# A change to a kernel

A Trainium2 kernel in raw Bass. Each change is traced through the code before it is run; then its result is given, and at the end why.

## The inputs

From the reference program:

~~~python
D_MODEL = 1024
BATCH = 1
SEQ = 128
DEPTH = 2
DEC_BATCH = 1
DEC_SEQ = 512
PAST_LEN = 128
GRID_W = 64
HGRN_HEADS = 8
HGRN_DK = 128
HGRN_DV = 128
HGRN_WIDTH = HGRN_HEADS * HGRN_DK
HGRN_CHUNK = 64
ATTN_HEADS = 16
KV_HEADS = 4
HEAD_DIM = 64
ATTN_WIDTH = ATTN_HEADS * HEAD_DIM
KV_WIDTH = KV_HEADS * HEAD_DIM
Q_BLOCK = 128
ATTN_SCALE = HEAD_DIM ** -0.5
ROPE_THETA = 10000.0
PEER_HEADS = 8
PEER_KEY_DIM = 256
PEER_HALF = PEER_KEY_DIM // 2
N_KEYS = 128
N_EXPERTS = N_KEYS * N_KEYS
PEER_TOPK = 16
PEER_BLOCK = 128
DEEPNORM_ALPHA = (2 * DEPTH) ** 0.25
DEEPNORM_BETA = (8 * DEPTH) ** -0.25
EPS = 1e-6
IN_SIZES = (HGRN_WIDTH, HGRN_WIDTH, HGRN_WIDTH, HGRN_WIDTH, HGRN_WIDTH, ATTN_WIDTH, KV_WIDTH, KV_WIDTH, D_MODEL, D_MODEL)
IN_COLS = sum(IN_SIZES)
IN_OFFSETS = tuple(np.cumsum(IN_SIZES)[:-1].tolist())
kernel_name = 'hybrid_hgrn2_gqa_peer_diffusion_step'
_drawn_inputs = setup_inputs
def setup_inputs(seed: int = 0) -> dict:
    key = jax.random.key(seed)
    ks = jax.random.split(key, 26)
    def nrm(k, shape, s):
        return jax.random.normal(k, shape, jnp.float32) * s
    D = D_MODEL
    return {
        'x_prompt': nrm(ks[0], (BATCH, SEQ, D), 1.0),
        'x_sample': nrm(ks[1], (DEC_BATCH, DEC_SEQ, D), 1.0),
        'cache_attn_k': nrm(ks[2], (DEC_BATCH, DEPTH, PAST_LEN, KV_HEADS, HEAD_DIM), 1.0),
        'cache_attn_v': nrm(ks[3], (DEC_BATCH, DEPTH, PAST_LEN, KV_HEADS, HEAD_DIM), 1.0),
        'state_hgrn': nrm(ks[4], (DEC_BATCH, DEPTH, 2, HGRN_HEADS, HGRN_DK, HGRN_DV), 0.5),
        'c': nrm(ks[5], (DEC_BATCH, D), 1.0),
        'c_ctx': nrm(ks[6], (D,), 1.0),
        'w_mod': nrm(ks[7], (DEPTH, D, 6 * D), 0.5 * D ** -0.5),
        'b_mod': nrm(ks[8], (DEPTH, 6 * D), 0.02),
        'w_in': nrm(ks[9], (DEPTH, D, IN_COLS), D ** -0.5),
        'hgrn_lb_logits': nrm(ks[10], (2, DEPTH, HGRN_WIDTH), 0.1),
        'hgrn_norm_g': 1.0 + nrm(ks[11], (DEPTH, HGRN_DV), 0.02),
        'q_norm_g': 1.0 + nrm(ks[12], (DEPTH, HEAD_DIM), 0.02),
        'k_norm_g': 1.0 + nrm(ks[13], (DEPTH, HEAD_DIM), 0.02),
        'w_branch_rec': nrm(ks[14], (DEPTH, HGRN_WIDTH, D), HGRN_WIDTH ** -0.5),
        'w_branch_att': nrm(ks[15], (DEPTH, ATTN_WIDTH, D), ATTN_WIDTH ** -0.5),
        'w_out': nrm(ks[16], (DEPTH, D, D), DEEPNORM_BETA * D ** -0.5),
        'ln1_g': 1.0 + nrm(ks[17], (DEPTH, D), 0.02),
        'ln1_b': nrm(ks[18], (DEPTH, D), 0.02),
        'ln2_g': 1.0 + nrm(ks[19], (DEPTH, D), 0.02),
        'ln2_b': nrm(ks[20], (DEPTH, D), 0.02),
        'peer_w_query': nrm(ks[21], (DEPTH, D, PEER_HEADS * PEER_KEY_DIM), D ** -0.5),
        'peer_sub_keys': nrm(ks[22], (DEPTH, PEER_HEADS, 2, N_KEYS, PEER_HALF), PEER_HALF ** -0.5),
        'peer_u': nrm(ks[23], (DEPTH, N_EXPERTS, D), D ** -0.5),
        'peer_v': nrm(ks[24], (DEPTH, N_EXPERTS, D), DEEPNORM_BETA),
    }
def setup_inputs(seed=0):
    import zlib
    import numpy as np
    out = dict(_drawn_inputs(seed))
    spreads = {}
    factors = {'cache_attn_k': 8.0,
     'cache_attn_v': 8.0,
     'state_hgrn': 8.0,
     'hgrn_norm_g': 8.0,
     'q_norm_g': 8.0,
     'k_norm_g': 7.553}
    for name, (base, spread) in spreads.items():
        noise = np.random.default_rng([zlib.crc32(name.encode()), seed]).standard_normal(out[name].shape)
        drawn = base * np.exp(spread * noise) if base else spread * noise
        out[name] = __import__('jax').numpy.asarray(drawn.astype(out[name].dtype))
    for name, factor in factors.items():
        out[name] = (out[name] * factor).astype(out[name].dtype)
    return out
~~~

## The kernel

This version passes the check below. Parts that the changes do not touch are left out, as marked.

~~~python
from contextlib import ExitStack
import numpy as np
import concourse.bass as bass
from concourse import mybir
F32 = mybir.dt.float32
U32 = mybir.dt.uint32
U8 = mybir.dt.uint8
ALU = mybir.AluOpType
ACT = mybir.ActivationFunctionType
AX = mybir.AxisListType
P = 128
DEPTH = 2
D = 1024
KD = D // P
NT = 5
T = NT * P
LAT = T - P
HALF = T // 2
HEADS = 8
KV = 4
HD = 64
QH = 16
GROUP = QH // KV
GRID_W = 64
PEER_H = 8
TOPK = 16
SLOTS = PEER_H * TOPK
NKEYS = 128
N_EXPERTS = NKEYS * NKEYS
CB = 512
ALPHA = float((2 * DEPTH) ** 0.25)
EPS = 1e-6
SCALE = HD ** -0.5
LOG_FLOOR = 2.0 ** -62
LEVELS = [64, 32, 16, 8, 4, 2, 1]
NL = len(LEVELS)
ROWS = 8
B_MOD, B_GATE, B_HEAD, B_KV, B_Q, B_MIX, B_OUT, B_SK, B_PQ = 0, 12, 14, 22, 23, 25, 33, 35, 36
NB = 40
SH1, SC1, G1, SH2, SC2, G2 = range(6)
def build(nc, ins, outs):
    with ExitStack() as ctx:
        def sb(name, shape, dt=F32):
            return ctx.enter_context(nc.sbuf_tensor(name, shape, dt))
        def sem(name):
            return ctx.enter_context(nc.semaphore(name))
        x = sb("x", [P, NT, D])
        ring = sb("ring", [P, 2, KD, CB])
        ident = sb("ident", [P, P])
# ... lines 50 to 60 left out
        omlb = sb("omlb", [P, DEPTH * 2 * HEADS])
        small = sb("small", [P, 256])
        layer_base = sb("layer_base", [P, 1])
        hT = sb("hT", [P, KD, T])
        late = sb("late", [P, 8192])
        arena = sb("arena", [P, 23900])
        banks = ctx.enter_context(nc.psum_tensor("banks", [P, 8, 512], F32))
        def pair(b, n=T):
            return banks[:, b:b + 2, :].rearrange("p a n -> p (a n)")[:, 0:n]
        def halves(b):
            return banks[:, b:b + 2, 0:HALF]
        class Region:
            def __init__(self, base, at=0):
                self.base, self.at = base, at
            def take(self, n):
                self.at += n
                assert self.at <= self.base.shape[1], (self.at, self.base.shape)
                return self.base[:, self.at - n:self.at]
        def r3(ap, b):
            return ap.rearrange("p (a b) -> p a b", b=b)
        sgate = r3(arena[:, 0:5120], D)
        orecT = r3(arena[:, 5120:10240], T)
        reg = Region(arena, 10240)
# ... lines 84 to 88 left out
        E = [reg.take(T) for _ in range(2)]
        X = [reg.take(T) for _ in range(2)]
# ... lines 91 to 93 left out
        S = [r3(reg2.take(4 * P), P) for _ in range(2)]
# ... lines 95 to 99 left out
        reg = Region(arena, 10240)
        qkv = r3(reg.take(NT * 1536), 1536)
        KT = r3(reg.take(2 * 768), 768)
# ... lines 103 to 109 left out
        PT = [r3(reg2.take(NT * LAT), LAT) for _ in range(2)]
# ... lines 111 to 113 left out
        reg = Region(arena, 15360)
# ... lines 115 to 123 left out
        h2 = r3(arena[:, 15360:20480], D)
        scores = arena[:, 0:10240].rearrange("p (t u n) -> p t u n", t=NT, n=NKEYS)
        qT = r3(arena[:, 10240:10240 + 4 * T], T)
        stage = arena[:, 10240:12288]
        work = arena[:, 12288:14336]
        reg = Region(late, 6144)
        tv = r3(reg.take(256), TOPK)
        ti = r3(reg.take(256), TOPK)
        tif = r3(reg.take(256), TOPK)
        bs, bp, bq, paf, pbf, e1, e2, av, gate = (reg.take(SLOTS) for _ in range(9))
        reg = Region(arena, 23552)
        wv, eidx, gsum = reg.take(SLOTS), reg.take(SLOTS), reg.take(PEER_H)
        idxs = reg.take(ROWS)
        hTf = hT[:, :, :].rearrange("p k t -> p (k t)")
        grow = [hTf[:, j * D:(j + 1) * D] for j in range(5)] + \
               [arena[:, 20480 + j * D:20480 + (j + 1) * D] for j in range(3)]
        acc = arena[:, 14336:15360]
# ... lines 141 to 144 left out
        w_free = [sem(f"w_free{s}") for s in range(2)]
        bank_free = [sem(f"bank_free{b}") for b in range(8)]
        to_act = [sem(f"to_act{b}") for b in range(8)]
# ... lines 148 to 155 left out
        exp_ready = [sem(f"exp_ready{b}") for b in range(2)]
        e_free = [sem(f"e_free{b}") for b in range(2)]
        x_ready = [sem(f"x_ready{b}") for b in range(2)]
        x_free = [sem(f"x_free{b}") for b in range(2)]
        kdt_ready, sc_ready, state_ready = sem("kdt_ready"), sem("sc_ready"), sem("state_ready")
        hnew_ready, hnew_sent = sem("hnew_ready"), sem("hnew_sent")
        osq_ready, ms_ready, rms_ready = sem("osq_ready"), sem("ms_ready"), sem("rms_ready")
# ... lines 163 to 166 left out
        qst_ready, qst_free, qts_ready = sem("qst_ready"), sem("qst_free"), sem("qts_ready")
        max_ready = [sem(f"max_ready{b}") for b in range(2)]
        prob_raw = [sem(f"prob_raw{b}") for b in range(2)]
        prob_ready = [sem(f"prob_ready{b}") for b in range(2)]
        prob_free = [sem(f"prob_free{b}") for b in range(2)]
        pt_ready = [sem(f"pt_ready{b}") for b in range(2)]
        pt_free = [sem(f"pt_free{b}") for b in range(2)]
        sg_ready = [sem(f"sg_ready{b}") for b in range(2)]
        sg_free = [sem(f"sg_free{b}") for b in range(2)]
        bc_ready, ln_full = sem("bc_ready"), sem("ln_full")
        var_ready, std_ready = sem("var_ready"), sem("std_ready")
        h2_ready, h2T_ready = sem("h2_ready"), sem("h2T_ready")
        sk_arrived, sk_ready, qt_ready = sem("sk_arrived"), sem("sk_ready"), sem("qt_ready")
        stage_ready, stage_free = sem("stage_ready"), sem("stage_free")
        soft_ready, softexp_ready = sem("soft_ready"), sem("softexp_ready")
        idx_ready, idx_staged = sem("idx_ready"), sem("idx_staged")
        row_full = [sem(f"row_full{j}") for j in range(ROWS)]
        row_free = [sem(f"row_free{j}") for j in range(ROWS)]
        dots_ready, gelu_ready = sem("dots_ready"), sem("gelu_ready")
        done, stored = sem("done"), sem("stored")
        def phase_barrier(eng, me):
            if me == "pool":
                for other in left:
                    eng.wait_ge(left[other], 1)
                    eng.sem_inc(left[other], -1)
                for other in left:
                    eng.drain().then_inc(enter[other], 1)
            else:
                eng.drain().then_inc(left[me], 1)
                eng.wait_ge(enter[me], 1)
                eng.sem_inc(enter[me], -1)
        INIT = 16 * 14
# ... lines 199 to 201 left out
        def _(sp):
            with sp.Fori(0, DEPTH * NB // 2) as i:
                for s in range(2):
                    sp.wait_ge(w_free[s], 1)
                    sp.sem_inc(w_free[s], -1)
                    sp.dma_start(ring[:, s].rearrange("p k n -> p (k n)"),
                                 ins["wblk"][bass.ds(2 * i + s, 1)].rearrange("a p n -> p (a n)")
                                 ).then_inc(w_full[s], 16)
            sp.wait_ge(done, 1)
            sp.dma_start(outs[0][0], x[:, 0, :]).then_inc(stored, 16)
            sp.dma_start(outs[1][0].rearrange("(t p) d -> p t d", p=P), x[:, 1:NT, :]
                         ).then_inc(stored, 16)
            sp.wait_ge(stored, 32)
        @block.gpsimd
        def _(pool):
            for s in w_free + e_free + x_free + prob_free + pt_free + sg_free + row_free + bank_free \
                    + [qst_free, stage_free]:
                pool.sem_inc(s, 1)
            pool.sem_inc(hnew_sent, 32)
            nc.gpsimd.memset(layer_base[:], 0.0)
            pool.wait_ge(init, INIT)
            with pool.Fori(0, DEPTH) as l:
# ... lines 224 to 267 left out
                with pool.Fori(0, NT) as t:
                    pool.wait_ge(idx_ready, 1)
                    pool.sem_inc(idx_ready, -1)
                    for table in ("peer_u", "peer_v"):
                        with pool.Fori(0, SLOTS // ROWS) as i:
                            for r in range(0, ROWS, ROWS // 2):
                                for j in range(r, r + ROWS // 2):
                                    pool.wait_ge(row_free[j], 1)
                                    pool.sem_inc(row_free[j], -1)
                                nc.gpsimd.tensor_copy(
                                    idxs[:, r:r + ROWS // 2].bitcast(U32),
                                    eidx[:, bass.ds(i * ROWS + r, ROWS // 2)].bitcast(U32)).then_inc(idx_staged, 1)
                                pool.wait_ge(idx_staged, 1)
                                pool.sem_inc(idx_staged, -1)
                                for j in range(r, r + ROWS // 2):
                                    nc.gpsimd.indirect_dma_start(
                                        grow[j], None, ins[table],
                                        bass.IndirectOffsetOnAxis(ap=idxs[:, j:j + 1].bitcast(U32), axis=0)
                                    ).then_inc(row_full[j], 16)
                phase_barrier(pool, "pool")
                phase_barrier(pool, "pool")
        @block.scalar
        def _(act):
# ... lines 291 to 305 left out
            def square_root(n):
                act.wait_ge(var_ready, 1)
                act.sem_inc(var_ready, -1)
                nc.scalar.activation(small[:, 0:n], small[:, 0:n], ACT.Sqrt).then_inc(std_ready, 1)
            with act.Fori(0, DEPTH) as l:
# ... lines 311 to 406 left out
                for kp in range(2):
                    with act.Fori(0, 4) as i:
                        act.wait_ge(to_act[6], 1)
                        act.sem_inc(to_act[6], -1)
                        nc.scalar.copy(qTs, pair(6)).then_inc(bank_free[6], 1)
                        act.drain().then_inc(qts_ready, 1)
                        def probs(u):
                            n = P if u % NT == 0 else T
                            act.wait_ge(max_ready[u % 2], 1)
                            act.sem_inc(max_ready[u % 2], -1)
                            act.wait_ge(prob_free[u % 2], 1)
                            act.sem_inc(prob_free[u % 2], -1)
                            nc.scalar.activation(pr[u % 2][:, 0:n], pair(2 * (u % 2), n), ACT.Exp,
                                                 bias=small[:, 128 + u % 2:129 + u % 2], scale=SCALE,
                                                 accum_out=small[:, 130 + u % 2:131 + u % 2]
                                                 ).then_inc(prob_raw[u % 2], 1)
                            act.drain().then_inc(bank_free[2 * (u % 2)], 1)
                        def evacuate(u):
# ... lines 425 to 427 left out
                            if qt == 0:
                                act.wait_ge(pt_free[half], 1)
                                act.sem_inc(pt_free[half], -1)
                                nc.scalar.copy(PTc[half], banks[:, 4, 0:P]).then_inc(bank_free[4], 1)
# ... lines 432 to 489 left out
                for c in range(2):
                    act.wait_ge(to_act[2 * c], 1)
                    act.sem_inc(to_act[2 * c], -1)
                    nc.scalar.copy(bca[:, c], pair(2 * c, D)).then_inc(bank_free[2 * c], 1)
                with act.Fori(0, NT) as t:
                    act.wait_ge(stage_free, 1)
                    act.sem_inc(stage_free, -1)
                    nc.scalar.copy(stage, arena[:, bass.ds(t * 2048, 2048)]).then_inc(stage_ready, 1)
                    act.wait_ge(soft_ready, 1)
                    act.sem_inc(soft_ready, -1)
                    nc.scalar.activation(gate, gate, ACT.Exp).then_inc(softexp_ready, 1)
                    act.wait_ge(dots_ready, 1)
                    act.sem_inc(dots_ready, -1)
                    nc.scalar.activation(av, av, ACT.Gelu).then_inc(gelu_ready, 1)
                phase_barrier(act, "act")
                square_root(NT)
                phase_barrier(act, "act")
        @block.tensor
        def _(pe):
            def project(b, s, c, rhs):
                pe.wait_ge(bank_free[b], 1)
                pe.sem_inc(bank_free[b], -1)
                for f in range(2):
                    for k in range(KD):
                        last = nc.tensor.matmul(banks[:, b + f, 0:HALF], ring[:, s, k, c:c + P],
                                                rhs[:, k, f * HALF:(f + 1) * HALF], start=k == 0, stop=k == KD - 1)
                return last
            def tokenwise(b, s, lhs, t):
                pe.wait_ge(bank_free[b], 1)
                pe.sem_inc(bank_free[b], -1)
                for k in range(KD):
                    last = nc.tensor.matmul(banks[:, b, :], lhs[:, k, t * P:(t + 1) * P], ring[:, s, k, :],
                                            start=k == 0, stop=k == KD - 1)
                return last
            def at(b, t):
                return banks[:, b + t // 4, t % 4 * P:(t % 4 + 1) * P]
            def spread(b, part, c):
                pe.wait_ge(bank_free[b], 1)
                pe.sem_inc(bank_free[b], -1)
                for k in range(KD):
                    last = nc.tensor.matmul(at(b, k), modv[:, part * 8 + k, c:c + 1].to_broadcast([P, P]),
                                            ident[:], start=True, stop=True)
                last.then_inc(to_act[b], 1)
            pe.wait_ge(init, INIT)
            pe.wait_ge(cond_ready, 1)
            with pe.Fori(0, DEPTH) as l:
# ... lines 536 to 569 left out
                with pe.Fori(0, HEADS // 2):
                    for s in range(2):
# ... lines 572 to 581 left out
                        last.then_inc(to_act[6], 1)
                        pe.drain().then_inc(w_free[s], 1)
                        for n in range(2 * NL):
                            b = 2 * (n % 2)
# ... lines 586 to 590 left out
                                xt = X[n % 2][:, t * P:(t + 1) * P]
                                last = nc.tensor.matmul(at(b, t), xt, xt, start=True, stop=True)
                            last.then_inc(to_dve[b], 1)
                            pe.drain().then_inc(x_free[n % 2], 1)
                        pe.wait_ge(ksum_ready, 1)
                        pe.sem_inc(ksum_ready, -1)
                        pe.wait_ge(bank_free[0], 1)
# ... lines 598 to 602 left out
                        for d in range(2):
# ... lines 604 to 607 left out
                            for t in range(NT):
                                last = nc.tensor.transpose(at(4 + 2 * d, t), X[d][:, t * P:(t + 1) * P], ident[:])
                            last.then_inc(to_act[4 + 2 * d], 1)
                            pe.drain().then_inc(x_free[d], 1)
                        pe.wait_ge(v_ready, 1)
                        pe.sem_inc(v_ready, -1)
                        for d in range(2):
# ... lines 615 to 664 left out
                for kp in range(2):
                    with pe.Fori(0, 4):
# ... lines 667 to 690 left out
                        def turn(u):
                            pe.wait_ge(prob_ready[u % 2], 1)
                            pe.sem_inc(prob_ready[u % 2], -1)
                            pe.wait_ge(bank_free[4], 1)
                            pe.sem_inc(bank_free[4], -1)
                            for j in range(1 if u % NT == 0 else NT):
                                last = nc.tensor.transpose(at(4, j), pr[u % 2][:, j * P:(j + 1) * P], ident[:])
                            last.then_inc(to_act[4], 1)
                            pe.drain().then_inc(prob_free[u % 2], 1)
                        def weigh(half):
                            rows = slice(64 * half, 64 * half + 64)
                            c = 1280 + (2 * kp + half) * HD
                            pe.wait_ge(pt_ready[half], 1)
                            pe.sem_inc(pt_ready[half], -1)
                            if half == 0:
                                pe.wait_ge(bank_free[6], 1)
                                pe.sem_inc(bank_free[6], -1)
                            nc.tensor.matmul(banks[rows, 7, 0:P], qkv[:, 0, c:c + HD], PTc[half], start=True, stop=True)
                            for j in range(NT):
                                lhs = qkv[:, j + 1, c:c + HD] if j < NT - 1 else vpast[:, c - 1280:c - 1280 + HD]
                                last = nc.tensor.matmul(banks[rows, 6, :], lhs, PT[half][:, j, :],
                                                        start=j == 0, stop=j == NT - 1)
                            last.then_inc(pt_free[half], 1)
# ... lines 714 to 771 left out
                with pe.Fori(0, 2) as i:
                    for s in range(2):
                        def match(u):
                            b = 4 + 2 * (u % 2)
                            pe.wait_ge(qt_ready, 1)
                            pe.sem_inc(qt_ready, -1)
                            pe.wait_ge(bank_free[b], 1)
                            pe.sem_inc(bank_free[b], -1)
                            for t in range(NT):
                                last = nc.tensor.matmul(
                                    at(b, t), qT[:, u, t * P:(t + 1) * P],
                                    skT[:, bass.ds((2 * i + s) * 4 + u, 1), :].rearrange("p a n -> p (a n)"),
                                    start=True, stop=True)
                            last.then_inc(to_dve[b], 1)
# ... lines 786 to 791 left out
                        match(3)
                        pe.drain().then_inc(w_free[s], 1)
                phase_barrier(pe, "pe")
                for c in range(2):
                    spread(2 * c, G2, c)
                phase_barrier(pe, "pe")
                phase_barrier(pe, "pe")
        @block.vector
        def _(dve):
            V = nc.vector
# ... lines 802 to 822 left out
            def inverse_root(n):
                dve.drain().then_inc(var_ready, 1)
                dve.wait_ge(std_ready, 1)
                dve.sem_inc(std_ready, -1)
                V.reciprocal(small[:, 0:n], small[:, 0:n])
                dve.drain()
# ... lines 829 to 849 left out
            def top16(values, indices, source, spare, n, count):
                src, alt = r3(source, n), r3(spare, n)
                for u in range(count):
                    V.max(values[:, u, 0:8], src[:, u, :])
                dve.drain()
                for u in range(count):
                    V.max_index(indices[:, u, 0:8], values[:, u, 0:8], src[:, u, :])
                for u in range(count):
                    V.match_replace(alt[:, u, :], values[:, u, 0:8], src[:, u, :], -3.0e38)
                dve.drain()
                for u in range(count):
                    V.max(values[:, u, 8:16], alt[:, u, :])
                dve.drain()
                for u in range(count):
                    V.max_index(indices[:, u, 8:16], values[:, u, 8:16], alt[:, u, :])
                dve.drain()
            with dve.Fori(0, DEPTH) as l:
# ... lines 867 to 887 left out
                with dve.Fori(0, HEADS) as h:
# ... lines 889 to 900 left out
                    def place(n):
                        b = 2 * (n % 2)
                        dve.wait_ge(to_dve[b], 1)
                        dve.sem_inc(to_dve[b], -1)
                        V.copy_predicated(r3(sc, P), masks[:, n:n + 1, :].to_broadcast([P, NT, P]),
                                          r3(pair(b), P)).then_inc(bank_free[b], 1)
                        dve.drain()
                    for n, (d, s) in enumerate(units):
                        lo, up = (hk[0], hq) if d == 0 else (hq, hk[1])
                        v = [y.rearrange("p (b s) -> p b s", s=2 * s) for y in (X[n % 2], E[n % 2], lo, up)]
                        dve.wait_ge(exp_ready[n % 2], 1)
                        dve.sem_inc(exp_ready[n % 2], -1)
                        dve.wait_ge(x_free[n % 2], 1)
                        dve.sem_inc(x_free[n % 2], -1)
                        V.tensor_tensor(v[0][:, :, 0:s], v[1][:, :, 0:s], v[2][:, :, 0:s], ALU.mult)
                        V.tensor_tensor(v[0][:, :, s:2 * s], v[1][:, :, s:2 * s], v[3][:, :, s:2 * s], ALU.mult
                                        ).then_inc(x_ready[n % 2], 1)
                        dve.drain().then_inc(e_free[n % 2], 1)
                        if n:
                            place(n - 1)
                    for n, (src, dst) in enumerate([(hq, qdec[0]), (hk[0], X[0]), (hq, qdec[1]), (hk[1], X[1])]):
                        dve.wait_ge(exp_ready[n % 2], 1)
                        dve.sem_inc(exp_ready[n % 2], -1)
                        if n % 2:
                            dve.wait_ge(x_free[n // 2], 1)
                            dve.sem_inc(x_free[n // 2], -1)
                        V.tensor_tensor(dst, E[n % 2], src, ALU.mult).then_inc(e_free[n % 2], 1)
                        if n % 2:
                            dve.drain().then_inc(x_ready[n // 2], 1)
                        if n == 0:
                            place(2 * NL - 1)
                    place(2 * NL)
                    dve.drain().then_inc(sc_ready, 1)
                    dve.wait_ge(tot_ready, 2)
                    dve.sem_inc(tot_ready, -2)
# ... lines 936 to 999 left out
                        def highest(u):
                            b = 2 * (u % 2)
                            dve.wait_ge(to_dve[b], 1)
                            dve.sem_inc(to_dve[b], -1)
                            c = small[:, 128 + u % 2:129 + u % 2]
                            V.reduce_max(c, pair(b, P if u % NT == 0 else T), AX.X)
                            dve.drain()
                            V.tensor_scalar(c, c, -SCALE, None, ALU.mult).then_inc(max_ready[u % 2], 1)
                        def normalise(u):
                            n = P if u % NT == 0 else T
                            dve.wait_ge(prob_raw[u % 2], 1)
                            dve.sem_inc(prob_raw[u % 2], -1)
                            c = small[:, 130 + u % 2:131 + u % 2]
                            V.reciprocal(c, c)
                            dve.drain()
                            V.tensor_scalar(pr[u % 2][:, 0:n], pr[u % 2][:, 0:n], c, None, ALU.mult
                                            ).then_inc(prob_ready[u % 2], 1)
# ... lines 1017 to 1054 left out
                for t in range(NT):
                    c = 2 * min(t, 1)
                    V.tensor_tensor(h2[:, t, :], x[:, t, :], bcb[:, c, :], ALU.mult)
                    dve.drain()
                    V.tensor_tensor(h2[:, t, :], h2[:, t, :], bcb[:, c + 1, :], ALU.add).then_inc(h2_ready, 1)
                with dve.Fori(0, 4) as i:
                    for u in range(4):
# ... lines 1062 to 1064 left out
                        V.tensor_copy(r3(arena[:, 0:10240], 2048)[:, :, bass.ds((i * 4 + u) * NKEYS, NKEYS)],
                                      r3(pair(b), P)).then_inc(bank_free[b], 1)
                phase_barrier(dve, "dve")
                with dve.Fori(0, NT) as t:
                    dve.wait_ge(stage_ready, 1)
                    dve.sem_inc(stage_ready, -1)
                    top16(tv, ti.bitcast(U32), stage, work, NKEYS, 2 * PEER_H)
# ... lines 1072 to 1076 left out
                    dve.drain()
                    top16(r3(bs, TOPK), r3(bp, TOPK).bitcast(U32), stage, work, TOPK * TOPK, PEER_H)
                    V.tensor_tensor(r3(gate, TOPK), r3(bs, TOPK), r3(bs, TOPK)[:, :, 0:1]
                                    .to_broadcast([P, PEER_H, TOPK]), ALU.subtract).then_inc(soft_ready, 1)
                    V.tensor_scalar(bq.bitcast(U32), bp.bitcast(U32), 4, None, ALU.logical_shift_right)
                    V.tensor_scalar(bp.bitcast(U32), bp.bitcast(U32), 15, None, ALU.bitwise_and)
                    dve.drain()
# ... lines 1084 to 1087 left out
                    for a, (pos, found) in enumerate([(paf, e1), (pbf, e2)]):
# ... lines 1089 to 1096 left out
                        dve.drain()
                    dve.drain().then_inc(stage_free, 1)
                    V.scalar_tensor_tensor(e1, e1, float(NKEYS), e2, ALU.mult, ALU.add)
                    dve.drain()
                    V.tensor_scalar(eidx.bitcast(U32), e1, layer_base[:], None, ALU.add).then_inc(idx_ready, 1)
                    dve.wait_ge(softexp_ready, 1)
                    dve.sem_inc(softexp_ready, -1)
                    V.tensor_reduce(gsum, r3(gate, TOPK), AX.X, ALU.add)
                    dve.drain()
                    V.reciprocal(gsum, gsum)
                    dve.drain()
                    V.tensor_tensor(r3(gate, TOPK), r3(gate, TOPK), gsum.unsqueeze(2)
                                    .to_broadcast([P, PEER_H, TOPK]), ALU.mult)
                    ht = h2[:, bass.ds(t, 1), :].rearrange("p a n -> p (a n)")
                    turns = SLOTS // ROWS
                    with dve.Fori(0, turns) as i:
                        for j in range(ROWS):
                            dve.wait_ge(row_full[j], (((l * NT + t) * 2) * turns + i + 1) * 16)
                            V.scalar_tensor_tensor(grow[j], grow[j], 1.0, ht, ALU.mult, ALU.mult,
                                                   accum_out=av[:, bass.ds(i * ROWS + j, 1)]
                                                   ).then_inc(row_free[j], 1)
                    dve.drain().then_inc(dots_ready, 1)
                    V.memset(acc, 0.0)
                    dve.wait_ge(gelu_ready, 1)
                    dve.sem_inc(gelu_ready, -1)
                    V.tensor_tensor(wv, av, gate, ALU.mult)
                    dve.drain()
                    with dve.Fori(0, turns) as i:
                        for j in range(ROWS):
                            dve.wait_ge(row_full[j], (((l * NT + t) * 2 + 1) * turns + i + 1) * 16)
                            V.scalar_tensor_tensor(acc, grow[j], wv[:, bass.ds(i * ROWS + j, 1)], acc,
                                                   ALU.mult, ALU.add).then_inc(row_free[j], 1)
                            dve.drain()
                    V.tensor_copy(ht, acc)
                phase_barrier(dve, "dve")
                for t in range(NT):
                    V.tensor_tensor(h2[:, t, :], h2[:, t, :], bca[:, min(t, 1), :], ALU.mult)
# ... lines 1134 to 1142 left out
def level_masks():
    j, i = np.meshgrid(np.arange(P), np.arange(P), indexing="ij")
    out = np.zeros((P, 2 * NL + 1, P), np.float32)
    for n, s in enumerate(LEVELS):
        same = (i // (2 * s)) == (j // (2 * s))
        out[:, 2 * n] = same & (i // s % 2 == 1) & (j // s % 2 == 0)
        out[:, 2 * n + 1] = same & (i // s % 2 == 0) & (j // s % 2 == 1)
    out[:, 2 * NL] = i == j
    return out.reshape(P, (2 * NL + 1) * P)
def rotary_tables():
    t = np.arange(LAT, dtype=np.float32)
    inv = (np.float32(10000.0) ** (-np.arange(HD // 4, dtype=np.float32) / np.float32(HD // 4))).astype(np.float32)
    ang = np.concatenate([np.floor(t / GRID_W)[:, None] * inv, (t % GRID_W)[:, None] * inv], axis=1).astype(np.float32)
    return [np.ascontiguousarray(f(ang).astype(np.float32).reshape(NT - 1, P, 32).transpose(1, 0, 2))
            for f in (np.cos, np.sin)]
def layout(inputs):
# ... lines 1159 to 1161 left out
    hq, hff, hfb, hi, hg, aq, ak, av, ga, gb = (w_in[:, :, off[n]:off[n + 1]] for n in range(10))
# ... lines 1163 to 1166 left out
    def block(w):
        return w.reshape(KD, P, CB).transpose(1, 0, 2).reshape(P, KD * CB)
# ... lines 1169 to 1186 left out
    return {
# ... lines 1188 to 1192 left out
        "iota": np.tile(np.arange(TOPK, dtype=np.float32), (P, 1)),
# ... lines 1194 to 1202 left out
def kernel(**inputs):
# ... lines 1204 to 1207 left out
    for name, a in layout(inputs).items():
        a = np.ascontiguousarray(a)
        arrays[f"in_{name}"] = a
        ins[name] = nc.dram_tensor(f"in_{name}", a.shape, mybir.dt.from_np(a.dtype), kind="ExternalInput").ap()
    shapes = [(1, P, D), (1, LAT, D), (DEPTH, P, KV * HD), (DEPTH, P, KV * HD), (DEPTH * 2 * HEADS, P, P)]
    outs = [nc.dram_tensor(f"out_{i}", s, F32, kind="ExternalOutput").ap() for i, s in enumerate(shapes)]
# ... lines 1214 to 1219 left out
~~~

## The check

Each version is built for the chip and then run in the instruction-level simulator with its race detector on. The run must end, and the outputs must be finite and agree with the reference within bounds. A version can fail by a data race, a semaphore race, a deadlock, NaN or inf, wrong values, a read of memory that it has not written, or a refusal by the build. The simulator fills memory that was never written with NaN and refuses most reads of bytes that still belong to an earlier tile. The race detector takes semaphore waits and drains, with what follows from them, as order. Queue order serves between TensorE's matmuls and transposes, except in the row-tile case below; on another engine it does not order a compute instruction's write after an earlier compute instruction's read, whatever the distance. It also counts as data races, when nothing orders them, two engines on one PSUM bank and 32-partition quadrant, reads included; two matmuls from different row tiles of one tiling mode into one bank and quadrant; and two Pool instructions in which different Q7 cores both read or both write the same 16 partitions, the cores being counted from each operand's start partition. A wait on an engine's compute instruction covers its earlier compute instructions. Most reads of SBUF or PSUM bytes last written under another tensor's name are refused, padding included.

## Change 1, to the kernel above

~~~diff
--- before.py
+++ after.py
@@ -35,6 +35,9 @@
 LEVELS = [64, 32, 16, 8, 4, 2, 1]
 NL = len(LEVELS)
 ROWS = 8
+TURNS = SLOTS // ROWS
+TURNS_A = 6
+PE_ROWS = 4
 B_MOD, B_GATE, B_HEAD, B_KV, B_Q, B_MIX, B_OUT, B_SK, B_PQ = 0, 12, 14, 22, 23, 25, 33, 35, 36
 NB = 40
 SH1, SC1, G1, SH2, SC2, G2 = range(6)
@@ -61,9 +64,10 @@
         omlb = sb("omlb", [P, DEPTH * 2 * HEADS])
         small = sb("small", [P, 256])
         layer_base = sb("layer_base", [P, 1])
+        diag = [sb(f"diag{j}", [P, P])[:, :] for j in range(2)]
         hT = sb("hT", [P, KD, T])
         late = sb("late", [P, 8192])
-        arena = sb("arena", [P, 23900])
+        arena = sb("arena", [P, 23552])
         banks = ctx.enter_context(nc.psum_tensor("banks", [P, 8, 512], F32))
         def pair(b, n=T):
             return banks[:, b:b + 2, :].rearrange("p a n -> p (a n)")[:, 0:n]
@@ -131,9 +135,8 @@
         ti = r3(reg.take(256), TOPK)
         tif = r3(reg.take(256), TOPK)
         bs, bp, bq, paf, pbf, e1, e2, av, gate = (reg.take(SLOTS) for _ in range(9))
-        reg = Region(arena, 23552)
-        wv, eidx, gsum = reg.take(SLOTS), reg.take(SLOTS), reg.take(PEER_H)
-        idxs = reg.take(ROWS)
+        wv = reg.take(SLOTS)
+        gsum, idxs = small[:, 232:240], small[:, 240:248]
         hTf = hT[:, :, :].rearrange("p k t -> p (k t)")
         grow = [hTf[:, j * D:(j + 1) * D] for j in range(5)] + \
                [arena[:, 20480 + j * D:20480 + (j + 1) * D] for j in range(3)]
@@ -156,7 +159,6 @@
         exp_ready = [sem(f"exp_ready{b}") for b in range(2)]
         e_free = [sem(f"e_free{b}") for b in range(2)]
         x_ready = [sem(f"x_ready{b}") for b in range(2)]
-        x_free = [sem(f"x_free{b}") for b in range(2)]
         kdt_ready, sc_ready, state_ready = sem("kdt_ready"), sem("sc_ready"), sem("state_ready")
         hnew_ready, hnew_sent = sem("hnew_ready"), sem("hnew_sent")
         osq_ready, ms_ready, rms_ready = sem("osq_ready"), sem("ms_ready"), sem("rms_ready")
@@ -168,7 +170,6 @@
         max_ready = [sem(f"max_ready{b}") for b in range(2)]
         prob_raw = [sem(f"prob_raw{b}") for b in range(2)]
         prob_ready = [sem(f"prob_ready{b}") for b in range(2)]
-        prob_free = [sem(f"prob_free{b}") for b in range(2)]
         pt_ready = [sem(f"pt_ready{b}") for b in range(2)]
         pt_free = [sem(f"pt_free{b}") for b in range(2)]
         sg_ready = [sem(f"sg_ready{b}") for b in range(2)]
@@ -178,11 +179,15 @@
         h2_ready, h2T_ready = sem("h2_ready"), sem("h2T_ready")
         sk_arrived, sk_ready, qt_ready = sem("sk_arrived"), sem("sk_ready"), sem("qt_ready")
         stage_ready, stage_free = sem("stage_ready"), sem("stage_free")
-        soft_ready, softexp_ready = sem("soft_ready"), sem("softexp_ready")
+        softexp_ready = sem("softexp_ready")
         idx_ready, idx_staged = sem("idx_ready"), sem("idx_staged")
         row_full = [sem(f"row_full{j}") for j in range(ROWS)]
         row_free = [sem(f"row_free{j}") for j in range(ROWS)]
-        dots_ready, gelu_ready = sem("dots_ready"), sem("gelu_ready")
+        dots_ready, gelu_ready, wv_ready = sem("dots_ready"), sem("gelu_ready"), sem("wv_ready")
+        acc_zero, acc_seen, acc_done = sem("acc_zero"), sem("acc_seen"), sem("acc_done")
+        acc_free = sem("acc_free")
+        diag_ready = [sem(f"diag_ready{j}") for j in range(2)]
+        diag_free = [sem(f"diag_free{j}") for j in range(2)]
         done, stored = sem("done"), sem("stored")
         def phase_barrier(eng, me):
             if me == "pool":
@@ -214,8 +219,8 @@
             sp.wait_ge(stored, 32)
         @block.gpsimd
         def _(pool):
-            for s in w_free + e_free + x_free + prob_free + pt_free + sg_free + row_free + bank_free \
-                    + [qst_free, stage_free]:
+            for s in w_free + e_free + pt_free + sg_free + row_free + bank_free + diag_free \
+                    + [qst_free, acc_free]:
                 pool.sem_inc(s, 1)
             pool.sem_inc(hnew_sent, 32)
             nc.gpsimd.memset(layer_base[:], 0.0)
@@ -276,7 +281,8 @@
                                     pool.sem_inc(row_free[j], -1)
                                 nc.gpsimd.tensor_copy(
                                     idxs[:, r:r + ROWS // 2].bitcast(U32),
-                                    eidx[:, bass.ds(i * ROWS + r, ROWS // 2)].bitcast(U32)).then_inc(idx_staged, 1)
+                                    arena[:, bass.ds(t * 2048 + i * ROWS + r, ROWS // 2)].bitcast(U32)
+                                ).then_inc(idx_staged, 1)
                                 pool.wait_ge(idx_staged, 1)
                                 pool.sem_inc(idx_staged, -1)
                                 for j in range(r, r + ROWS // 2):
@@ -414,8 +420,6 @@
                             n = P if u % NT == 0 else T
                             act.wait_ge(max_ready[u % 2], 1)
                             act.sem_inc(max_ready[u % 2], -1)
-                            act.wait_ge(prob_free[u % 2], 1)
-                            act.sem_inc(prob_free[u % 2], -1)
                             nc.scalar.activation(pr[u % 2][:, 0:n], pair(2 * (u % 2), n), ACT.Exp,
                                                  bias=small[:, 128 + u % 2:129 + u % 2], scale=SCALE,
                                                  accum_out=small[:, 130 + u % 2:131 + u % 2]
@@ -491,16 +495,33 @@
                     act.wait_ge(to_act[2 * c], 1)
                     act.sem_inc(to_act[2 * c], -1)
                     nc.scalar.copy(bca[:, c], pair(2 * c, D)).then_inc(bank_free[2 * c], 1)
-                with act.Fori(0, NT) as t:
-                    act.wait_ge(stage_free, 1)
-                    act.sem_inc(stage_free, -1)
-                    nc.scalar.copy(stage, arena[:, bass.ds(t * 2048, 2048)]).then_inc(stage_ready, 1)
-                    act.wait_ge(soft_ready, 1)
-                    act.sem_inc(soft_ready, -1)
-                    nc.scalar.activation(gate, gate, ACT.Exp).then_inc(softexp_ready, 1)
+                nc.scalar.copy(stage, arena[:, 0:2048]).then_inc(stage_ready, 1)
+                def peer_act(t, more):
                     act.wait_ge(dots_ready, 1)
                     act.sem_inc(dots_ready, -1)
+                    nc.scalar.activation(gate, gate, ACT.Exp).then_inc(softexp_ready, 1)
                     nc.scalar.activation(av, av, ACT.Gelu).then_inc(gelu_ready, 1)
+                    if more:
+                        act.wait_ge(stage_free, 1)
+                        act.sem_inc(stage_free, -1)
+                        nc.scalar.copy(stage, arena[:, bass.ds((t + 1) * 2048, 2048)]).then_inc(stage_ready, 1)
+                    act.wait_ge(wv_ready, 1)
+                    act.sem_inc(wv_ready, -1)
+                    for first, count, mine in ((0, TURNS_A, ROWS), (TURNS_A, TURNS - TURNS_A, PE_ROWS)):
+                        with act.Fori(0, count) as i:
+                            for j in range(mine):
+                                act.wait_ge(diag_free[j % 2], 1)
+                                act.sem_inc(diag_free[j % 2], -1)
+                                nc.scalar.activation(diag[j % 2], ident[:], ACT.Copy,
+                                                     scale=wv[:, bass.ds((i + first) * ROWS + j, 1)]
+                                                     ).then_inc(diag_ready[j % 2], 1)
+                    act.wait_ge(to_act[4], 1)
+                    act.sem_inc(to_act[4], -1)
+                    nc.scalar.copy(h2[:, bass.ds(t, 1), :].rearrange("p a n -> p (a n)"), pair(4, D)
+                                   ).then_inc(bank_free[4], 1)
+                with act.Fori(0, NT - 1) as t:
+                    peer_act(t, True)
+                peer_act(NT - 1, False)
                 phase_barrier(act, "act")
                 square_root(NT)
                 phase_barrier(act, "act")
@@ -591,7 +612,6 @@
                                 xt = X[n % 2][:, t * P:(t + 1) * P]
                                 last = nc.tensor.matmul(at(b, t), xt, xt, start=True, stop=True)
                             last.then_inc(to_dve[b], 1)
-                            pe.drain().then_inc(x_free[n % 2], 1)
                         pe.wait_ge(ksum_ready, 1)
                         pe.sem_inc(ksum_ready, -1)
                         pe.wait_ge(bank_free[0], 1)
@@ -608,7 +628,6 @@
                             for t in range(NT):
                                 last = nc.tensor.transpose(at(4 + 2 * d, t), X[d][:, t * P:(t + 1) * P], ident[:])
                             last.then_inc(to_act[4 + 2 * d], 1)
-                            pe.drain().then_inc(x_free[d], 1)
                         pe.wait_ge(v_ready, 1)
                         pe.sem_inc(v_ready, -1)
                         for d in range(2):
@@ -696,7 +715,6 @@
                             for j in range(1 if u % NT == 0 else NT):
                                 last = nc.tensor.transpose(at(4, j), pr[u % 2][:, j * P:(j + 1) * P], ident[:])
                             last.then_inc(to_act[4], 1)
-                            pe.drain().then_inc(prob_free[u % 2], 1)
                         def weigh(half):
                             rows = slice(64 * half, 64 * half + 64)
                             c = 1280 + (2 * kp + half) * HD
@@ -794,6 +812,33 @@
                 phase_barrier(pe, "pe")
                 for c in range(2):
                     spread(2 * c, G2, c)
+                with pe.Fori(0, NT) as t:
+                    pe.wait_ge(acc_zero, 1)
+                    pe.sem_inc(acc_zero, -1)
+                    pe.wait_ge(bank_free[4], 1)
+                    pe.sem_inc(bank_free[4], -1)
+                    for c in range(2):
+                        last = nc.tensor.matmul(banks[:, 4 + c, :], ident[:], acc[:, c * CB:(c + 1) * CB],
+                                                start=True, stop=False, skip_group_check=True)
+                    last.then_inc(acc_seen, 1)
+                    for first, count, mine in ((0, TURNS_A, ROWS), (TURNS_A, TURNS - TURNS_A, PE_ROWS)):
+                        with pe.Fori(0, count) as i:
+                            for j in range(mine):
+                                pe.wait_ge(diag_ready[j % 2], 1)
+                                pe.sem_inc(diag_ready[j % 2], -1)
+                                pe.wait_ge(row_full[j], (((l * NT + t) * 2 + 1) * TURNS + first + i + 1) * 16)
+                                nc.tensor.matmul(banks[:, 4, :], diag[j % 2], grow[j][:, 0:CB], start=False,
+                                                 stop=False, skip_group_check=True)
+                                nc.tensor.matmul(banks[:, 5, :], diag[j % 2], grow[j][:, CB:D], start=False,
+                                                 stop=False, skip_group_check=True).then_inc(row_free[j], 1)
+                                pe.drain().then_inc(diag_free[j % 2], 1)
+                    pe.wait_ge(acc_done, 1)
+                    pe.sem_inc(acc_done, -1)
+                    for c in range(2):
+                        last = nc.tensor.matmul(banks[:, 4 + c, :], ident[:], acc[:, c * CB:(c + 1) * CB],
+                                                start=False, stop=True, skip_group_check=True)
+                    last.then_inc(to_act[4], 1)
+                    pe.drain().then_inc(acc_free, 1)
                 phase_barrier(pe, "pe")
                 phase_barrier(pe, "pe")
         @block.vector
@@ -904,31 +949,26 @@
                         dve.sem_inc(to_dve[b], -1)
                         V.copy_predicated(r3(sc, P), masks[:, n:n + 1, :].to_broadcast([P, NT, P]),
                                           r3(pair(b), P)).then_inc(bank_free[b], 1)
-                        dve.drain()
                     for n, (d, s) in enumerate(units):
                         lo, up = (hk[0], hq) if d == 0 else (hq, hk[1])
                         v = [y.rearrange("p (b s) -> p b s", s=2 * s) for y in (X[n % 2], E[n % 2], lo, up)]
                         dve.wait_ge(exp_ready[n % 2], 1)
                         dve.sem_inc(exp_ready[n % 2], -1)
-                        dve.wait_ge(x_free[n % 2], 1)
-                        dve.sem_inc(x_free[n % 2], -1)
                         V.tensor_tensor(v[0][:, :, 0:s], v[1][:, :, 0:s], v[2][:, :, 0:s], ALU.mult)
                         V.tensor_tensor(v[0][:, :, s:2 * s], v[1][:, :, s:2 * s], v[3][:, :, s:2 * s], ALU.mult
                                         ).then_inc(x_ready[n % 2], 1)
-                        dve.drain().then_inc(e_free[n % 2], 1)
                         if n:
                             place(n - 1)
+                        dve.drain().then_inc(e_free[n % 2], 1)
                     for n, (src, dst) in enumerate([(hq, qdec[0]), (hk[0], X[0]), (hq, qdec[1]), (hk[1], X[1])]):
                         dve.wait_ge(exp_ready[n % 2], 1)
                         dve.sem_inc(exp_ready[n % 2], -1)
-                        if n % 2:
-                            dve.wait_ge(x_free[n // 2], 1)
-                            dve.sem_inc(x_free[n // 2], -1)
                         V.tensor_tensor(dst, E[n % 2], src, ALU.mult).then_inc(e_free[n % 2], 1)
                         if n % 2:
                             dve.drain().then_inc(x_ready[n // 2], 1)
                         if n == 0:
                             place(2 * NL - 1)
+                    dve.drain()
                     place(2 * NL)
                     dve.drain().then_inc(sc_ready, 1)
                     dve.wait_ge(tot_ready, 2)
@@ -1065,7 +1105,7 @@
                         V.tensor_copy(r3(arena[:, 0:10240], 2048)[:, :, bass.ds((i * 4 + u) * NKEYS, NKEYS)],
                                       r3(pair(b), P)).then_inc(bank_free[b], 1)
                 phase_barrier(dve, "dve")
-                with dve.Fori(0, NT) as t:
+                def choose_experts(t):
                     dve.wait_ge(stage_ready, 1)
                     dve.sem_inc(stage_ready, -1)
                     top16(tv, ti.bitcast(U32), stage, work, NKEYS, 2 * PEER_H)
@@ -1077,7 +1117,7 @@
                     dve.drain()
                     top16(r3(bs, TOPK), r3(bp, TOPK).bitcast(U32), stage, work, TOPK * TOPK, PEER_H)
                     V.tensor_tensor(r3(gate, TOPK), r3(bs, TOPK), r3(bs, TOPK)[:, :, 0:1]
-                                    .to_broadcast([P, PEER_H, TOPK]), ALU.subtract).then_inc(soft_ready, 1)
+                                    .to_broadcast([P, PEER_H, TOPK]), ALU.subtract)
                     V.tensor_scalar(bq.bitcast(U32), bp.bitcast(U32), 4, None, ALU.logical_shift_right)
                     V.tensor_scalar(bp.bitcast(U32), bp.bitcast(U32), 15, None, ALU.bitwise_and)
                     dve.drain()
@@ -1098,36 +1138,48 @@
                     dve.drain().then_inc(stage_free, 1)
                     V.scalar_tensor_tensor(e1, e1, float(NKEYS), e2, ALU.mult, ALU.add)
                     dve.drain()
-                    V.tensor_scalar(eidx.bitcast(U32), e1, layer_base[:], None, ALU.add).then_inc(idx_ready, 1)
-                    dve.wait_ge(softexp_ready, 1)
-                    dve.sem_inc(softexp_ready, -1)
-                    V.tensor_reduce(gsum, r3(gate, TOPK), AX.X, ALU.add)
-                    dve.drain()
-                    V.reciprocal(gsum, gsum)
-                    dve.drain()
-                    V.tensor_tensor(r3(gate, TOPK), r3(gate, TOPK), gsum.unsqueeze(2)
-                                    .to_broadcast([P, PEER_H, TOPK]), ALU.mult)
+                    V.tensor_scalar(arena[:, bass.ds(t * 2048, SLOTS)].bitcast(U32), e1, layer_base[:], None,
+                                    ALU.add).then_inc(idx_ready, 1)
+                def peer_dve(t, more):
                     ht = h2[:, bass.ds(t, 1), :].rearrange("p a n -> p (a n)")
-                    turns = SLOTS // ROWS
-                    with dve.Fori(0, turns) as i:
+                    with dve.Fori(0, TURNS) as i:
                         for j in range(ROWS):
-                            dve.wait_ge(row_full[j], (((l * NT + t) * 2) * turns + i + 1) * 16)
+                            dve.wait_ge(row_full[j], (((l * NT + t) * 2) * TURNS + i + 1) * 16)
                             V.scalar_tensor_tensor(grow[j], grow[j], 1.0, ht, ALU.mult, ALU.mult,
                                                    accum_out=av[:, bass.ds(i * ROWS + j, 1)]
                                                    ).then_inc(row_free[j], 1)
                     dve.drain().then_inc(dots_ready, 1)
-                    V.memset(acc, 0.0)
+                    dve.wait_ge(acc_free, 1)
+                    dve.sem_inc(acc_free, -1)
+                    V.memset(acc, 0.0).then_inc(acc_zero, 1)
+                    dve.wait_ge(softexp_ready, 1)
+                    dve.sem_inc(softexp_ready, -1)
+                    V.tensor_reduce(gsum, r3(gate, TOPK), AX.X, ALU.add)
+                    dve.drain()
+                    V.reciprocal(gsum, gsum)
+                    dve.drain()
+                    V.tensor_tensor(r3(gate, TOPK), r3(gate, TOPK), gsum.unsqueeze(2)
+                                    .to_broadcast([P, PEER_H, TOPK]), ALU.mult)
+                    dve.drain()
                     dve.wait_ge(gelu_ready, 1)
                     dve.sem_inc(gelu_ready, -1)
-                    V.tensor_tensor(wv, av, gate, ALU.mult)
-                    dve.drain()
-                    with dve.Fori(0, turns) as i:
-                        for j in range(ROWS):
-                            dve.wait_ge(row_full[j], (((l * NT + t) * 2 + 1) * turns + i + 1) * 16)
-                            V.scalar_tensor_tensor(acc, grow[j], wv[:, bass.ds(i * ROWS + j, 1)], acc,
+                    V.tensor_tensor(wv, av, gate, ALU.mult).then_inc(wv_ready, 1)
+                    dve.drain()
+                    if more:
+                        choose_experts(t + 1)
+                    dve.wait_ge(acc_seen, 1)
+                    dve.sem_inc(acc_seen, -1)
+                    with dve.Fori(0, TURNS - TURNS_A) as i:
+                        for j in range(PE_ROWS, ROWS):
+                            dve.wait_ge(row_full[j], (((l * NT + t) * 2 + 1) * TURNS + TURNS_A + i + 1) * 16)
+                            V.scalar_tensor_tensor(acc, grow[j], wv[:, bass.ds((i + TURNS_A) * ROWS + j, 1)], acc,
                                                    ALU.mult, ALU.add).then_inc(row_free[j], 1)
                             dve.drain()
-                    V.tensor_copy(ht, acc)
+                    dve.drain().then_inc(acc_done, 1)
+                choose_experts(0)
+                with dve.Fori(0, NT - 1) as t:
+                    peer_dve(t, True)
+                peer_dve(NT - 1, False)
                 phase_barrier(dve, "dve")
                 for t in range(NT):
                     V.tensor_tensor(h2[:, t, :], h2[:, t, :], bca[:, min(t, 1), :], ALU.mult)
~~~

### Trace

1. Hunks in order.
- Constants: `TURNS` = 16, `TURNS_A` = 6, `PE_ROWS` = 4.
- New `diag0`, `diag1` [128,128]; `arena` 23900 → 23552 columns.
- `wv` moves into `late`; `gsum`, `idxs` into `small[:, 232:248]`; `eidx` goes.
- Semaphores removed: `x_free`, `prob_free`, `soft_ready`. Added: `wv_ready`, `acc_zero`, `acc_seen`, `acc_done`, `acc_free`, `diag_ready`, `diag_free`.
- Pool initial increments: `stage_free` dropped, `diag_free`, `acc_free` added.
- Pool index copy reads `arena[t*2048 + …]`.
- `probs`: `prob_free` wait removed.
- ACT `peer_act`: `stage`, `gate`, `av`, `diag`, banks 4-5 → `h2`.
- PE: `x_free`, `prob_free` drains removed; new accumulation into banks 4-5.
- DVE HGRN: `x_free` waits removed, drains moved.
- DVE `choose_experts`, `peer_dve`.

2. Space. `late` region starts at 6144: 3×256 + 9×128 + 128 = 2048, ending at 8192, the tensor's size; the assert holds. SBUF change per partition: +1024 B, −348×4 = −1392 B, a net shrink. `grow[7]` ends at 20480+3072 = 23552, inside `arena`. Semaphores: five removed, nine added.

3. Is `stage_free` balanced? DVE: `dve.drain().then_inc(stage_free, 1)` sits in `choose_experts`, called as `choose_experts(0)` and for t+1 = 1..4: five increments per layer. ACT waits only under `if more:`, four times per layer; the first copy `nc.scalar.copy(stage, arena[:, 0:2048])` has no wait. Initial value is now 0.
Layer 0: choose(0) → 1; `peer_act(0)` consumes → 0, copies tile 1; choose(1) → 1; and so on; `peer_act(3)` consumes the increment of choose(3), copies tile 4; choose(4) → 1; `peer_act(4, False)` does not wait. Layer 0 ends at 1.

4. Layer 1 starts at 1. choose(0) takes it to 2. `peer_act(0)` waits ≥1, which the leftover increment of layer 0 already meets. Does the data stay safe? ACT first passes `act.wait_ge(dots_ready, 1)`, raised by `dve.drain().then_inc(dots_ready, 1)` in `peer_dve(t)`, which follows choose(t) with its drains. So every read of `stage` by choose(t) is complete before the copy, and the increment of choose(t) is also ordered before the wait. The next increment, choose(t+1), stands behind `dve.wait_ge(stage_ready, 1)`, raised by the copy after the wait and decrement. Values: 2 → 1 → 2 …, ending at 2. No increment runs unordered with a wait; the count is slack, and the wait is redundant. This is a possible semaphore complaint, not a certain one.

5. `X` without `x_free`. Unit n writes `X[n % 2]`, last read by PE matmuls of unit n−2, whose last carries `to_dve[b]`. `place(n-2)` runs in trip n−1 and waits on `to_dve[b]`, so the write in trip n follows. Final loop: `X[0]` (n=1) was last read by unit 12, placed in trip 13; `X[1]` (n=3) by unit 13, placed at n == 0. Both are covered. `place(13)` and `place(14)` both write `sc`; the new `dve.drain()` separates them, and `place(12)` is followed by the trip's drain.
Next head: unit 0 writes `X[0]`, last read by the transposes, which raise `to_act[4 + 2*d]`. The state matmuls after them and DVE's waits on them are in left-out lines; `ms_ready`, `state_ready` are declared but their use is unseen. No finding rests here.

6. `pr` without `prob_free`. `probs(u+2)` overwrites `pr[u % 2]`, read by `turn(u)`, whose last transpose raises `to_act[4]`. Cover needs `evacuate(u)` before `probs(u+2)` on ACT, or `score(u+2)` after `turn(u)` on PE. Both orders are in left-out lines (evacuate, score); not decidable.

7. Indices in `arena[t*2048 : +128]`. DVE writes them at the end of choose(t), after `stage_ready` from ACT's copy of that same range, so the copy's read is complete. Pool reads after `idx_ready`. choose(t+1) writes a different range, so Pool's tile t `peer_v` reads are untouched. `idx_ready` for t+1 comes after `dots_ready` t, which follows Pool's decrement for t through `row_full`. Highest address 4×2048+128 = 8320, below `stage` at 10240.

8. `gate`, `av`, `wv`. ACT Exp on `gate` follows `dots_ready`, whose drain covers the subtract. choose(t+1) rewrites `gate` after the `dve.drain()` behind the `wv` multiply. Does DVE's write of `wv` for t+1 race ACT's `diag` reads for t? DVE passes `dve.wait_ge(acc_free, 1)` first; `acc_free` follows PE's waits on every `diag_ready` of tile t, including the last activation's. Closed by that chain. `av` is rewritten by DVE after `gelu_ready` and a drain.

9. `diag`. ACT issues 6×8 + 10×4 = 88 activations, PE consumes 88, alternating j%2; each slot starts at 1 free and returns through `pe.drain().then_inc(diag_free…)`. Slot coverage: turns 0-5 all eight rows on PE; turns 6-15 rows 0-3 on PE, 4-7 on DVE: 48+40+40 = 128. `diag.T @ grow` scales row p by `wv[p]`. `row_full` target for l=0, t=0, first=6, i=0: (16+6+1)×16 = 368, the 23rd DMA; DVE's formula gives the same.

10. `row_free[j]` for j 4-7 gets increments from DVE, then PE, then DVE. Each is followed by Pool's wait, decrement and DMA before the next consumer passes `row_full`, so only one is outstanding. PE's increment sits on the bank 5 matmul; the Trainium skill's "TensorE: Matmul & The Clock Gate" states that matmuls finish in program order, so the bank 4 read is covered.
Deadlock? DVE in choose(t+1) needs `stage_ready`; ACT copies before its `wv_ready` wait and needs only `stage_free`, already raised. Pool then waits at turn 7 on `row_free[4..7]`, which DVE supplies after choose and `acc_seen`. No cycle.

11. PSUM. Banks 4 and 5 each get `start=True` with zero `acc`, full 128×512, setting all bits; later matmuls accumulate, per the Trainium skill's "PSUM — Partial Sum Buffer". PE takes `bank_free[4]`; ACT copies `pair(4, D)` after `to_act[4]` and returns it. PE's next tile waits on that. `acc`: memset after `acc_free`, PE read after `acc_zero`, DVE writes after `acc_seen`, PE read after `acc_done`. ACT writes `h2[t]` after a chain through `dots_ready` t, the last DVE read; the barrier precedes the final `h2` multiply.

12. ACT neighbours. `bca` copies then the `stage` copy touch different bytes. The copy into `stage` for layer start follows the phase barrier. `diag` writes of one slot are ordered through `diag_free`. `small[232:248]` lies clear of the printed uses (0:n, 128:132); `gsum` and `idxs` are written before they are read, and other users of `small` are left out.

13. Weighing. No printed access is unordered and no wait is unsatisfiable. The surplus `stage_free` count in layer 1 is the one defect; its increments all lie on ordered chains, so it ranks as possible only. The removed `prob_free` and cross-head `x_free` depend on left-out lines. The riskiest new access is ACT's overwrite of `stage` in layer 1, closed by `act.wait_ge(dots_ready, 1)`. The forecast is a pass, with a semaphore race on `stage_free` the leading alternative.

Verdict before the run: it passes the check (chance of passing: 57 in 100).

### Result

The version passed the check.

## Why change 1 passed

A near version failed with a data race:

~~~text
RaceCondition: Single-core race (core 0)
WRITE(arena) without proper synchronization with prior op READ(arena) which is PE instruction #4071, but this WRITE is only synchronized with PE instructions through #4070.
Prior Instruction I-3701 :  PE Matmult out=[dt.float32@banks_set+2048:[[4096, 128], [1, 512]]] in=[dt.float32@arena_set+14336:[[23552, 128], [1, 512]], dt.float32@ident_set:[[128, 128], [1, 128]]] start_tensor_calc=False stop_tensor_calc=True tile_size=(128, 128) tile_position=(0, 0) 
Current Instruction I-4847 : DVE Memset out=[dt.float32@arena_set+14336:[[23552, 128], [1, 1024]]] mode=Const constant=0  update:S[acc_zero]++1
~~~

From that version to this one:

~~~diff
--- before.py
+++ after.py
@@ -186,4 +186,5 @@
         dots_ready, gelu_ready, wv_ready = sem("dots_ready"), sem("gelu_ready"), sem("wv_ready")
         acc_zero, acc_seen, acc_done = sem("acc_zero"), sem("acc_seen"), sem("acc_done")
+        acc_free = sem("acc_free")
         diag_ready = [sem(f"diag_ready{j}") for j in range(2)]
         diag_free = [sem(f"diag_free{j}") for j in range(2)]
@@ -220,5 +221,5 @@
         def _(pool):
             for s in w_free + e_free + pt_free + sg_free + row_free + bank_free + diag_free \
-                    + [qst_free]:
+                    + [qst_free, acc_free]:
                 pool.sem_inc(s, 1)
             pool.sem_inc(hnew_sent, 32)
@@ -838,4 +839,5 @@
                                                 start=False, stop=True, skip_group_check=True)
                     last.then_inc(to_act[4], 1)
+                    pe.drain().then_inc(acc_free, 1)
                 phase_barrier(pe, "pe")
                 phase_barrier(pe, "pe")
@@ -1148,4 +1150,6 @@
                                                    ).then_inc(row_free[j], 1)
                     dve.drain().then_inc(dots_ready, 1)
+                    dve.wait_ge(acc_free, 1)
+                    dve.sem_inc(acc_free, -1)
                     V.memset(acc, 0.0).then_inc(acc_zero, 1)
                     dve.wait_ge(softexp_ready, 1)
~~~

The fragile spot is `acc` (`arena[:, 14336:15360]`), now shared by VectorE and TensorE. The near version's message names the pair. I-3701 is the closing matmul into bank 4 (`banks_set+2048`, `start=False, stop=True`), which reads `acc[:, 0:512]`. I-4847 is `V.memset(acc, 0.0).then_inc(acc_zero, 1)` of the next tile.

Without `acc_free`, VectorE was ordered only through PE #4070. That is likely the last `diag` matmul, reached through `row_free`, Pool and `row_full`. The closing matmuls raise `to_act[4]`, which goes to ScalarE, and VectorE's first wait on anything ScalarE raises after `to_act[4]` is `softexp_ready`, which comes after the memset.

The deciding rule comes from the message: a write needs a wait chain covering another engine's earlier read. This version supplies it. `pe.drain().then_inc(acc_free, 1)` follows both closing matmuls, and `dve.wait_ge(acc_free, 1)` precedes the memset. The Trainium skill's "PSUM — Partial Sum Buffer" states that a drain waits until the engine is idle, so the increment means both reads are complete. Pool's initial increment admits the first tile; each layer has five waits and five increments.

In the kernel before the change only VectorE touched `acc` in the printed lines, and `dve.drain().then_inc(dots_ready, 1)` separated `V.tensor_copy(ht, acc)` from the next memset. A chip run of either version: not run.

The trace in hindsight. Step 11 decided it: "memset after `acc_free`" is the order that the near version lacked. Step 13 ranked the `stage` overwrite as riskiest, while the near run points to `acc`.

The `stage_free` surplus of steps 3 and 4 (five increments against four waits per layer) is in the passing version and raised no semaphore race.

Step 5 (cross-head `X`), step 6 (`pr`) and step 12 (other users of `small`, ScalarE's barrier before the first `stage` copy) rested on left-out lines. The pass settles these for the simulator only.

To carry over. When a change makes TensorE read an SBUF buffer that VectorE clears every trip, check that a semaphore raised after TensorE's last read of it reaches VectorE before the clear. An increment that only ScalarE waits on does not order that write unless VectorE then waits first, directly or through other engines, on something ScalarE raises after that wait.
